# Double-buffering the projection weights and gate sigmoids in the merge stage, with preparation moved one tile ahead on ScalarE and VectorE

A Trainium2 kernel in raw Bass, reviewed for correctness before it was run.

## The reference

~~~python
import math
import jax, jax.numpy as jnp
from jax import lax
import numpy as np
D_MODEL = 1024
BATCH = 1
SEQ = 2048
DEPTH = 1
HEAD_DIM = 64
A_HEADS = 8
B_HEADS = 8
B_KV_HEADS = 2
IDX_HEADS = 4
IDX_DIM = 64
TOPK_MAX = 256
WINDOW = 128
BLOCK = 128
N_BUCKETS = 32
MAX_DISTANCE = 128
D_FF = 3072
CONV_W = 3
LN_EPS = 1e-5
ALPHA = (2 * DEPTH) ** 0.25
BETA = (8 * DEPTH) ** -0.25
A_Q = A_HEADS * HEAD_DIM
A_KV = HEAD_DIM
IDX_Q = IDX_HEADS * IDX_DIM
IDX_K = IDX_DIM
IDX_W = IDX_HEADS
B_Q = B_HEADS * HEAD_DIM
B_KV = B_KV_HEADS * HEAD_DIM
GATE = 2 * D_MODEL
IN_SIZES = (A_Q, A_KV, A_KV, IDX_Q, IDX_K, IDX_W, B_Q, B_KV, B_KV, GATE)
IN_VALUE_SLOTS = (2, 8)
D_IN = sum(IN_SIZES)
SPLIT_POINTS = tuple(int(c) for c in np.cumsum(IN_SIZES)[:-1])
kernel_name = "hybrid_dsa_swa_sink_gated_deepnorm"
def layer_norm(x, g, b):
    xf = x.astype(jnp.float32)
    mu = jnp.mean(xf, axis=-1, keepdims=True)
    var = jnp.mean(jnp.square(xf - mu), axis=-1, keepdims=True)
    return ((xf - mu) * lax.rsqrt(var + LN_EPS)).astype(x.dtype) * g + b
def t5_bucket(dist):
    max_exact = N_BUCKETS // 2
    d = jnp.maximum(dist, 0)
    df = jnp.maximum(d, 1).astype(jnp.float32)
    large = max_exact + (jnp.log(df / max_exact) / math.log(MAX_DISTANCE / max_exact)
                         * (N_BUCKETS - max_exact)).astype(jnp.int32)
    large = jnp.minimum(large, N_BUCKETS - 1)
    return jnp.where(d < max_exact, d, large)
def sparse_attention(q, k, v, qi, ki, wi, bias_a):
    bsz, s_len = q.shape[0], q.shape[1]
    topk = min(TOPK_MAX, s_len // 4)
    n_blk = s_len // BLOCK
    key_pos = jnp.arange(s_len, dtype=jnp.int32)
    scale = HEAD_DIM ** -0.5
    gather = jax.vmap(lambda t, idx: t[idx])
    def block(n):
        start = n * BLOCK
        qb = lax.dynamic_slice_in_dim(q, start, BLOCK, axis=1)
        qib = lax.dynamic_slice_in_dim(qi, start, BLOCK, axis=1)
        wib = lax.dynamic_slice_in_dim(wi, start, BLOCK, axis=1)
        q_pos = start + jnp.arange(BLOCK, dtype=jnp.int32)
        dots = jnp.einsum('bqhd,bkd->bqhk', qib, ki, preferred_element_type=jnp.float32)
        score = jnp.einsum('bqh,bqhk->bqk', wib.astype(jnp.float32), jax.nn.relu(dots))
        causal = key_pos[None, :] <= q_pos[:, None]
        score = jnp.where(causal[None], score, -jnp.inf)
        _, sel = lax.top_k(score, topk)
        valid = sel <= q_pos[None, :, None]
        kg = gather(k, sel)
        vg = gather(v, sel)
        logits = jnp.einsum('bqhd,bqkd->bhqk', qb, kg,
                            preferred_element_type=jnp.float32) * scale
        bias = bias_a[t5_bucket(q_pos[None, :, None] - sel)]
        logits = logits + jnp.transpose(bias, (0, 3, 1, 2)).astype(jnp.float32)
        logits = jnp.where(valid[:, None], logits, -jnp.inf)
        p = jax.nn.softmax(logits, axis=-1)
        return jnp.einsum('bhqk,bqkd->bqhd', p.astype(v.dtype), vg)
    out = lax.map(block, jnp.arange(n_blk, dtype=jnp.int32))
    return jnp.transpose(out, (1, 0, 2, 3, 4)).reshape(bsz, s_len, A_HEADS * HEAD_DIM)
def sliding_window_attention(q, k, v, sinks, bias_b):
    bsz, s_len = q.shape[0], q.shape[1]
    n_blk = s_len // BLOCK
    grp = B_HEADS // B_KV_HEADS
    scale = HEAD_DIM ** -0.5
    qb = q.reshape(bsz, n_blk, BLOCK, B_KV_HEADS, grp, HEAD_DIM)
    def band(t):
        tp = jnp.pad(t, ((0, 0), (BLOCK, 0), (0, 0), (0, 0)))
        tb = tp.reshape(bsz, n_blk + 1, BLOCK, B_KV_HEADS, HEAD_DIM)
        return jnp.concatenate([tb[:, :-1], tb[:, 1:]], axis=2)
    kb, vb = band(k), band(v)
    logits = jnp.einsum('bnqhgd,bnkhd->bnhgqk', qb, kb,
                        preferred_element_type=jnp.float32) * scale
    i = jnp.arange(BLOCK, dtype=jnp.int32)[:, None]
    j = jnp.arange(2 * BLOCK, dtype=jnp.int32)[None, :]
    dist = i + BLOCK - j
    bias = bias_b[t5_bucket(dist)]
    bias = jnp.transpose(bias, (2, 0, 1)).reshape(B_KV_HEADS, grp, BLOCK, 2 * BLOCK)
    key_pos = jnp.arange(n_blk, dtype=jnp.int32)[:, None, None] * BLOCK - BLOCK + j[None]
    mask = (dist >= 0)[None] & (dist < WINDOW)[None] & (key_pos >= 0)
    logits = jnp.where(mask[None, :, None, None], logits + bias.astype(jnp.float32), -jnp.inf)
    sink = sinks.astype(jnp.float32).reshape(B_KV_HEADS, grp)[None, None, :, :, None, None]
    m = jnp.maximum(jnp.max(logits, axis=-1, keepdims=True), sink)
    e = jnp.exp(logits - m)
    p = e / (jnp.sum(e, axis=-1, keepdims=True) + jnp.exp(sink - m))
    o = jnp.einsum('bnhgqk,bnkhd->bnqhgd', p.astype(v.dtype), vb)
    return o.reshape(bsz, s_len, B_HEADS * HEAD_DIM)
def token_mixer(x, w_in, w_pa, w_pb, w_o, sinks, rel_bias):
    bsz, s_len, _ = x.shape
    z = x @ w_in
    qa, ka, va, qi, ki, wi, qb, kb, vb, gate = jnp.split(z, SPLIT_POINTS, axis=-1)
    wi = wi * (IDX_HEADS ** -0.5 * IDX_DIM ** -0.5)
    ya = sparse_attention(qa.reshape(bsz, s_len, A_HEADS, HEAD_DIM), ka, va,
                          qi.reshape(bsz, s_len, IDX_HEADS, IDX_DIM), ki, wi,
                          rel_bias[:, :A_HEADS])
    yb = sliding_window_attention(qb.reshape(bsz, s_len, B_HEADS, HEAD_DIM),
                                  kb.reshape(bsz, s_len, B_KV_HEADS, HEAD_DIM),
                                  vb.reshape(bsz, s_len, B_KV_HEADS, HEAD_DIM),
                                  sinks, rel_bias[:, A_HEADS:])
    g = jax.nn.sigmoid(gate)
    merged = g[..., :D_MODEL] * (ya @ w_pa) + g[..., D_MODEL:] * (yb @ w_pb)
    return merged @ w_o
def conv_ffn(x, w_up, conv_w, conv_b, w_down):
    s_len = x.shape[1]
    u = x @ w_up
    up = jnp.pad(u, ((0, 0), (CONV_W - 1, 0), (0, 0)))
    c = conv_b + sum(up[:, j:j + s_len] * conv_w[j] for j in range(CONV_W))
    gte, val = c[..., :D_FF], c[..., D_FF:]
    return (jax.nn.gelu(gte) * val) @ w_down
def setup_inputs(seed: int = 0) -> dict:
    key = jax.random.key(seed)
    ks = jax.random.split(key, 16)
    f32 = jnp.float32
    nrm = lambda k, shape, s: jax.random.normal(k, shape, f32) * s
    col_scale = jnp.concatenate([
        jnp.full((n,), BETA if idx in IN_VALUE_SLOTS else 1.0, f32)
        for idx, n in enumerate(IN_SIZES)])
    return {
        "x": nrm(ks[0], (BATCH, SEQ, D_MODEL), 1.0),
        "w_in": nrm(ks[1], (DEPTH, D_MODEL, D_IN), D_MODEL ** -0.5) * col_scale,
        "w_pa": nrm(ks[2], (DEPTH, A_Q, D_MODEL), A_Q ** -0.5 * BETA),
        "w_pb": nrm(ks[3], (DEPTH, B_Q, D_MODEL), B_Q ** -0.5 * BETA),
        "w_o": nrm(ks[4], (DEPTH, D_MODEL, D_MODEL), D_MODEL ** -0.5 * BETA),
        "attn_sinks": nrm(ks[5], (DEPTH, B_HEADS), 0.5),
        "rel_bias": nrm(ks[6], (N_BUCKETS, A_HEADS + B_HEADS), 0.5),
        "ln1_g": 1.0 + nrm(ks[7], (DEPTH, D_MODEL), 0.02),
        "ln1_b": nrm(ks[8], (DEPTH, D_MODEL), 0.02),
        "w_up": nrm(ks[9], (DEPTH, D_MODEL, 2 * D_FF), D_MODEL ** -0.5 * BETA),
        "conv_w": nrm(ks[10], (DEPTH, CONV_W, 2 * D_FF), CONV_W ** -0.5),
        "conv_b": nrm(ks[11], (DEPTH, 2 * D_FF), 0.02),
        "w_down": nrm(ks[12], (DEPTH, D_FF, D_MODEL), D_FF ** -0.5 * BETA),
        "ln2_g": 1.0 + nrm(ks[13], (DEPTH, D_MODEL), 0.02),
        "ln2_b": nrm(ks[14], (DEPTH, D_MODEL), 0.02),
    }
def reference(x, w_in, w_pa, w_pb, w_o, attn_sinks, rel_bias, ln1_g, ln1_b,
              w_up, conv_w, conv_b, w_down, ln2_g, ln2_b):
    for l in range(DEPTH):
        mix = token_mixer(x, w_in[l], w_pa[l], w_pb[l], w_o[l], attn_sinks[l], rel_bias)
        x = layer_norm(ALPHA * x + mix, ln1_g[l], ln1_b[l])
        ffn = conv_ffn(x, w_up[l], conv_w[l], conv_b[l], w_down[l])
        x = layer_norm(ALPHA * x + ffn, ln2_g[l], ln2_b[l])
    return x
_drawn_inputs = setup_inputs
def setup_inputs(seed=0):
    import zlib
    import numpy as np
    out = dict(_drawn_inputs(seed))
    spreads = {}
    factors = {'w_pa': 4.281,
     'w_pb': 3.557,
     'w_o': 2.741,
     'attn_sinks': 29.528,
     'rel_bias': 7.048,
     'ln1_g': 7.754,
     'ln1_b': 8.184,
     'conv_b': 8.0,
     'ln2_g': 7.512,
     'ln2_b': 7.876}
    for name, (base, spread) in spreads.items():
        noise = np.random.default_rng([zlib.crc32(name.encode()), seed]).standard_normal(out[name].shape)
        drawn = base * np.exp(spread * noise) if base else spread * noise
        out[name] = __import__('jax').numpy.asarray(drawn.astype(out[name].dtype))
    for name, factor in factors.items():
        out[name] = (out[name] * factor).astype(out[name].dtype)
    return out
~~~

## The kernel before

This version passed the check below.

Parts that the change does not touch are left out, as marked.

~~~python
from contextlib import ExitStack
import concourse.bass as bass
from concourse import mybir
ALU = mybir.AluOpType
ACT = mybir.ActivationFunctionType
AX = mybir.AxisListType
F32 = mybir.dt.float32
F32R = mybir.dt.float32r
BF16 = mybir.dt.bfloat16
I32 = mybir.dt.int32
P = 128
SEQ, DM, DH = 2048, 1024, 64
NB = SEQ // P
KT = DM // P
HEADS = 8
QW = HEADS * P
IDX_HEADS, TOPK, WINDOW = 4, 256, 128
NBUCKET, MAXDIST = 32, 128
DFF = 3072
FT = DFF // P
ALPHA = 2.0 ** 0.25
EPS = 1e-5
SCALE = DH ** -0.5
C_QA, C_KA, C_QI, C_KI, C_WI, C_QB, C_KB, C_VB, C_G = 0, 512, 640, 896, 960, 964, 1476, 1604, 1732
D_IN = C_G + 2 * DM
NEG = -1.0e30
LOW = -3.0e38
CH = 512
NCH = SEQ // CH
BAND = 384
class Stage:
# ... lines 32 to 41 left out
    def sb(self, name, shape, dt):
        return self.ctx.enter_context(self.nc.sbuf_tensor(f"{self.name}_{name}", shape, dt))
    def ps(self, name, shape, dt=F32):
        return self.ctx.enter_context(self.nc.psum_tensor(f"{self.name}_{name}", shape, dt))
    def sem(self, name):
        self.sems.append(self.nc.alloc_semaphore(f"{self.name}_{name}"))
# ... lines 48 to 88 left out
def stage_project(nc, x, w_in, zt, xhi, xlo, ident):
    with Stage(nc, "prj") as s:
        RX = 3
# ... lines 92 to 102 left out
        G = 2 * NB
# ... lines 104 to 155 left out
        def _(dve):
# ... lines 157 to 162 left out
            dve.wait_ge(whid, 1)
            dve.tensor_tensor(wlo[:], wraw[:], f32(whi[:]), ALU.subtract).then_inc(wlod, 1)
def stage_index(nc, zt, score, ident):
    with Stage(nc, "idx") as s:
# ... lines 167 to 180 left out
        FIRST = TOPK // P
# ... lines 182 to 203 left out
        def _(act):
            for i in range(IDX_HEADS + 1):
                act.wait_ge(ld, 32 * (i + 1))
                act.activation(qst[:, i, :] if i < IDX_HEADS else khh[:], raw[:], ACT.Copy).then_inc(rd, 1)
            for i, (n, c, w) in enumerate(work):
                for h in range(IDX_HEADS):
# ... lines 210 to 214 left out
        def _(dve):
            for i in range(IDX_HEADS):
                dve.wait_ge(rd, i + 1)
                dve.tensor_tensor(qst[DH:P, i, :], raw[DH:P], f32(qst[DH:P, i, :]), ALU.subtract).then_inc(sub, 1)
            dve.wait_ge(rd, IDX_HEADS + 1)
            dve.tensor_tensor(klo[:], raw[0:DH], f32(khh[0:DH]), ALU.subtract).then_inc(sub, 1)
            dve.wait_ge(trs, 1)
            dve.tensor_scalar(wi[:], dots[:, 0, 0:NB * IDX_HEADS].rearrange("p (n h) -> p n h", n=NB),
                              IDX_HEADS ** -0.5 * DH ** -0.5, None, ALU.mult).then_inc(wiv, 1)
            dve.wait_ge(wiv, 1)
            dve.wait_ge(trid, 1)
            links = 0
            link = s.sem("link")
            for i, (n, c, w) in enumerate(work):
# ... lines 229 to 245 left out
                if diag:
                    dve.wait_ge(link, links)
                    dve.tensor_tensor(sc[:, i % 2, w - P:w], sc[:, i % 2, w - P:w], tri[:], ALU.add).then_inc(ac, 1)
        @block.tensor
        def _(pe):
# ... lines 251 to 264 left out
def stage_select(nc, w_in, zt, score, mask, xhi, xlo):
    with Stage(nc, "sel") as s:
# ... lines 267 to 276 left out
        TURNS = 31
        GM = max(len(g) for g in groups)
        WIDE = max(sum((n + 1) * P for n in g) for g in groups)
# ... lines 280 to 292 left out
        STEPS = [len(b) + 5 for b in groups]
# ... lines 294 to 322 left out
        def _(act):
# ... lines 324 to 326 left out
            def split(t):
                act.wait_ge(ldw[t % 2], 16 * (t // 2 + 1))
                if t >= 2:
                    act.wait_ge(mm, NCH * (t - 1))
                act.activation(whi[:, t % 2], wraw[:, t % 2], ACT.Copy).then_inc(whid, 1)
            load(0)
            load(1)
            split(0)
            def evacuate(t, c):
# ... lines 336 to 342 left out
                if t and c == 0:
                    act.wait_ge(st, 16 * t)
                act.activation(out[:, c, :], acc[:, 4 * (t % 2) + c, :], ACT.Copy).then_inc(ev, 1)
                if c == NCH - 1:
                    act.wait_ge(ev, NCH * (t + 1))
                    act.dma_start(zt[tiles[t]:tiles[t] + P, :], out[:].rearrange("p c f -> p (c f)")).then_inc(st, 16)
            n_sg = 0
            def count(g, t):
                nonlocal n_sg
                act.wait_ge(dv, base[g] + STEPS[g] * t + 1)
                for i in range(len(groups[g]) - on_act[g], len(groups[g])):
# ... lines 354 to 357 left out
                    act.activation(junk[:, 0:w], src, ACT.Sign, scale=-1.0, bias=cand[:, i:i + 1].bitcast(F32),
                                   accum_out=signs[:]).then_inc(sg, 1)
                    n_sg += 1
                    act.wait_ge(sg, n_sg)
                    act.activation(cnt[:, i:i + 1], signs[:], ACT.Copy, scale=-0.5, bias=w / 2.0).then_inc(ac, 1)
            for _, is_count, a, b in due:
                if is_count:
# ... lines 365 to 371 left out
        def _(pool):
            for _, g, t in sorted(low + [(at + 2.0, g, 0) for at, g in ends]):
                if g < 0:
                    pool.wait_ge(whid, t + 1)
                    pool.tensor_tensor(wlo[:, t % 2], wraw[:, t % 2], f32(whi[:, t % 2]), ALU.subtract).then_inc(wlod, 1)
                    continue
                m, na = len(groups[g]), on_act[g]
                pool.wait_ge(dv, base[g] + TURNS * STEPS[g])
                pool.tensor_tensor(thr[:, 0:m], thr[:, 0:m], neg1[:, 0:m], ALU.add).then_inc(adj, 1)
                pool.wait_ge(dv, base[g] + TURNS * STEPS[g] + na + 1)
                pool.tensor_tensor(thr[:, m - na:m], thr[:, m - na:m], up1[:, m - na:m], ALU.add).then_inc(adj, 1)
        @block.tensor
        def _(pe):
# ... lines 385 to 394 left out
        def _(dve):
# ... lines 396 to 401 left out
            for g, blocks in enumerate(groups):
# ... lines 403 to 423 left out
                with dve.Fori(0, TURNS) as r:
# ... lines 425 to 427 left out
                    for i, n in enumerate(blocks[:m - na]):
# ... lines 429 to 431 left out
                        dve.tensor_scalar((gt, eq)[i % 2][:, 0:w], scs[:, off[i]:off[i] + w], cand[:, i:i + 1].bitcast(F32), 0.0,
                                          ALU.is_ge, ALU.add, accum_out=cnt[:, i:i + 1]).then_inc(dv, 1)
                    dve.wait_ge(dv, v0 + 1 + m - na)
                    dve.wait_ge(ac, r * na + (turns_before[g] + na))
                    dve.scalar_tensor_tensor(ok[:, 0:m], cnt[:, 0:m], TOPK - 0.5, neg[:, 0:m], ALU.is_ge, ALU.not_equal).then_inc(dv, 1 + na)
                    dve.wait_ge(dv, v0 + 2 + m)
                    dve.tensor_scalar(okm[:, 0:m], ok[:, 0:m], -1.0, None, ALU.mult).then_inc(dv, 1)
                    dve.wait_ge(dv, v0 + 3 + m)
                    dve.scalar_tensor_tensor(thr[:, 0:m], okm[:, 0:m], bit[:, 0:1], thr[:, 0:m], ALU.bitwise_and, ALU.bitwise_or).then_inc(dv, 1)
# ... lines 441 to 454 left out
                for i, n in enumerate(blocks):
# ... lines 456 to 467 left out
                    if n_st:
                        dve.wait_ge(stm, n_st)
                    dve.tensor_scalar(msk[:, 0:w], sel[:, 0:w], -1.0, -NEG, ALU.add, ALU.mult).then_inc(mkd, 1)
                    n_st += 16
def stage_attend(nc, kind, zt, mask, bands, sinks, yt, ident):
    with Stage(nc, f"att{kind}") as s:
        KV = 1 + kind
        AHEAD = 1 + kind
        NQ = AHEAD + 1
        C_Q = C_QB if kind else C_QA
        KROW = [C_KB, C_KB + DH] if kind else [C_KA]
        VROW = C_VB if kind else C_KA
# ... lines 480 to 489 left out
        PS = 3 - kind
# ... lines 491 to 514 left out
        S = {n: s.sem(n) for n in names}
# ... lines 516 to 588 left out
        def _(pool):
# ... lines 590 to 597 left out
            for n in range(NB):
                pool.wait_ge(S["ovr"], 4 * (n + 1))
                pool.wait_ge(S["rc"], n + 1)
                pool.tensor_tensor(y[:], y[:], den[:], ALU.mult).then_inc(S["yd"], 1)
                pool.wait_ge(S["yd"], n + 1)
                pool.dma_start(yt[kind, :, n * P:(n + 1) * P].rearrange("(a p) q -> p a q", p=P), y[:]).then_inc(S["sty"], 16)
            pool.wait_ge(S["sty"], 16 * NB)
        @block.scalar
        def _(act):
            for i in range(KV):
                act.wait_ge(S["ld"], 32 * (i + 1))
                act.activation(khh[:, i, :], flat, ACT.Copy).then_inc(S["rnd"], 1)
            for t in range(4):
                act.wait_ge(S["tp"], t + 1)
                src = banks[:, t * CH:(t + 1) * CH].rearrange("p (n c) -> p n c", n=4)
                for g in range(KV):
                    c = g * DH if kind else DH
                    act.activation(vhi[:, g, 4 * t:4 * t + 4, 0:DH], src[:, :, c:c + DH], ACT.Copy).then_inc(S["tpe"], 1)
            act.wait_ge(S["ld"], 32 * KV + 16 + 32)
            act.activation(bhi[:].rearrange("p a b -> p (a b)"), flat, ACT.Copy).then_inc(S["rnd"], 1)
            act.wait_ge(S["ld"], 32 * KV + 16 + 32 + 16)
            act.activation(bq[:].rearrange("p a b -> p (a b)"), flat, ACT.Copy).then_inc(S["bdone"], 1)
            def queries(n):
                act.wait_ge(S[f"lq{n % 2}"], 32 * (n // 2 + 1))
                if n >= NQ:
                    act.wait_ge(S["std"], first_step[n - NQ + 1])
                act.activation(qst[:, n % NQ, :], raw[:, n % 2, :], ACT.Copy, scale=SCALE).then_inc(S["qr"], 1)
                act.activation(q2[0:DH, n % NQ, :], raw[0:DH, n % 2, :], ACT.Copy, scale=SCALE).then_inc(S["qr"], 1)
            def exponential(n, i):
                k = first_step[n] + i
                act.wait_ge(S["std"], k + 1)
                if k >= PS:
                    act.wait_ge(S["pv"], k - PS + 1)
                    act.wait_ge(S["pl"], k - PS + 1)
                act.activation(pf[:, k % PS, :], stp[:, k % 2, :], ACT.Exp).then_inc(S["ex"], 1)
                act.wait_ge(S["ex"], k + 1)
                act.activation(phi[:, k % PS, :], pf[:, k % PS, :], ACT.Copy).then_inc(S["ph"], 1)
                if kind and i == len(keys[n]) - 1:
                    act.wait_ge(S["sa"], n + 1)
                    act.activation(aux[DH:P, :], aux[DH:P, :], ACT.Exp).then_inc(S["es"], 1)
            act.wait_ge(S["bdone"], 2)
            for op, n, x in plan:
# ... lines 640 to 643 left out
                elif op == "max":
                    act.wait_ge(S["nm"], n + 1)
                    act.activation(q2[DH:P, n % NQ, :], sq[DH:P].rearrange("p a b -> p (a b)"), ACT.Copy).then_inc(S["q2d"], 1)
        @block.vector
        def _(dve):
            dve.wait_ge(S["c0"], 1)
            for i in range(KV):
                dve.wait_ge(S["rnd"], i + 1)
                dve.tensor_tensor(klo[0:DH, i, :], flat[0:DH], f32(khh[0:DH, i, :]), ALU.subtract).then_inc(S["kdone"], 1)
            for t in range(4):
                src = banks[:, t * CH:(t + 1) * CH].rearrange("p (n c) -> p n c", n=4)
                for g in range(KV):
                    c = g * DH if kind else DH
                    dve.wait_ge(S["tpe"], KV * (t + 1))
                    dve.tensor_tensor(vlo[:, g, 4 * t:4 * t + 4, 0:DH], src[:, :, c:c + DH], f32(vhi[:, g, 4 * t:4 * t + 4, 0:DH]),
                                      ALU.subtract).then_inc(S["vdone"], 1)
            dve.wait_ge(S["rnd"], KV + 1)
            dve.tensor_tensor(blo[:].rearrange("p a b -> p (a b)"), flat, f32(bhi[:].rearrange("p a b -> p (a b)")),
                              ALU.subtract).then_inc(S["bdone"], 1)
            dve.tensor_copy(idb[:], ident[:]).then_inc(S["cst"], 1)
            dve.tensor_copy(idr[:], ident[:]).then_inc(S["cst"], 1)
            dve.tensor_scalar(nid[:], ident[:], -1.0, None, ALU.mult).then_inc(S["cst"], 1)
            dve.tensor_copy(irep[:].rearrange("p (a b) -> p a b", a=4),
                            ident[:].rearrange("p (a b) -> p a b", a=1).broadcast_to([P, 4, P])).then_inc(S["cst"], 1)
# ... lines 668 to 694 left out
            def negmax(n):
# ... lines 696 to 702 left out
                dve.tensor_tensor(dg[:].rearrange("p (h q) -> p h q", h=HEADS),
                                  nid[:].rearrange("p (o q) -> p o q", o=1).broadcast_to([P, HEADS, P]),
                                  mm8[:].rearrange("p (h o) -> p h o", o=1).broadcast_to([P, HEADS, P]),
                                  ALU.mult).then_inc(S["dgd"], 1)
            def low_part(n, i):
                k = first_step[n] + i
                if kind and i == len(keys[n]) - 1:
# ... lines 710 to 712 left out
                    dve.tensor_tensor(aux[DH:P].rearrange("p (h q) -> p h q", h=HEADS),
                                      f32(q2[DH:P, n % NQ, :]).rearrange("p (h q) -> p h q", h=HEADS),
                                      snk[DH:P].rearrange("p (h o) -> p h o", o=1).broadcast_to([DH, HEADS, P]),
                                      ALU.add).then_inc(S["sa"], 1)
                dve.wait_ge(S["ph"], k + 1)
                if k >= PS:
                    dve.wait_ge(S["pv"], k - PS + 1)
                dve.tensor_tensor(plo[:, k % PS, :], pf[:, k % PS, :], f32(phi[:, k % PS, :]), ALU.subtract).then_inc(S["pl"], 1)
            def finish(n):
                dve.wait_ge(S["pv"], first_step[n + 1])
# ... lines 723 to 728 left out
                for e in range(2):
                    rows = slice(e * DH, (e + 1) * DH)
                    if kind:
                        dve.tensor_tensor(den[rows], oe[DH:P, :, e, :], ae[:, :, e, :], ALU.add).then_inc(S["ovr"], 1)
                    else:
                        dve.tensor_copy(den[rows], oe[DH:P, :, e, :]).then_inc(S["ovr"], 1)
# ... lines 735 to 738 left out
            for op, n, x in plan:
                if op == "logits" and n == 0 and x == 0:
                    low_part(0, 0)
                if op == "q":
                    dve.wait_ge(S["qr"], 2 * (n + 1))
                    dve.scalar_tensor_tensor(qst[DH:P, n % NQ, :], raw[DH:P, n % 2, :], SCALE, f32(qst[DH:P, n % NQ, :]),
                                             ALU.mult, ALU.subtract).then_inc(S["qd"], 1)
                elif op == "top":
                    maxima(n, x)
# ... lines 748 to 758 left out
        def _(pe):
# ... lines 760 to 814 left out
                    cols = slice(g * CH, (g + 1) * CH)
                    pe.matmul(o, khh[:, ks, j * P:(j + 1) * P], qst[:, n % NQ, cols], start=True, stop=False)
                    last = pe.matmul(o, klo[0:DH + 1, ks, j * P:(j + 1) * P], q2[0:DH + 1, n % NQ, cols], start=False,
                                     stop=near is None and not masked)
                    if masked:
                        m = msk[:, n % 3, j * P:(j + 1) * P] if n >= 2 else cm[:, P:2 * P]
                        last = pe.matmul(o, m, irep[:], start=False, stop=near is None)
                    if near is not None:
                        pe.matmul(o, idr[:], bhi[:, near, cols], start=False, stop=False)
                        last = pe.matmul(o, idr[:], blo[:, near, cols], start=False, stop=True)
                last.then_inc(S["std"], 1)
            def values(n, i):
                j = keys[n][i]
                k = first_step[n] + i
                first, final = i == 0, i == len(keys[n]) - 1
                pe.wait_ge(S["ph"], k + 1)
                pe.wait_ge(S["pl"], k + 1)
                if first and n:
                    pe.wait_ge(S["ovr"], 4 * n)
                for g in range(2):
                    cols = slice(g * CH, (g + 1) * CH)
                    v1, v2 = vhi[:, g * kind, j, :], vlo[:, g * kind, j, :]
                    pe.matmul(ov[:, cols], v1, phi[:, k % PS, cols], start=first, stop=False)
                    pe.matmul(ov[:, cols], v1, plo[:, k % PS, cols], start=False, stop=False)
                    last = pe.matmul(ov[:, cols], v2, phi[:, k % PS, cols], start=False, stop=final)
                last.then_inc(S["pv"], 1)
            for op, n, x in plan:
                if op == "top":
                    dots(n, x)
                elif op == "max":
                    spread(n)
                elif op == "logits":
                    logits(n, x)
                elif op == "values":
                    values(n, x)
def stage_merge(nc, x, zt, yt, w_pa, w_pb, w_o, ln_g, ln_b, x1):
    with Stage(nc, "mrg") as s:
        NQ, TQ = 4, CH
        wor = s.sb("wor", [P, KT, P], F32)
        woh = s.sb("woh", [P, KT, DM], F32R)
        wol = s.sb("wol", [P, KT, DM], F32R)
        yr = s.sb("yr", [P, 2, 4, TQ], F32)
        yh = s.sb("yh", [P, 2, 4, TQ], F32R)
        yl = s.sb("yl", [P, 2, 4, TQ], F32R)
        pr = s.sb("pr", [P, 2, 4, P], F32)
        ph = s.sb("ph", [P, 2, 4, P], F32R)
        pl = s.sb("pl", [P, 2, 4, P], F32R)
        gr = s.sb("gr", [P, 2, TQ], F32)
        sg = s.sb("sg", [P, 2, TQ], F32)
        mf = s.sb("mf", [P, TQ], F32)
        mh = s.sb("mh", [P, KT, TQ], F32R)
        ml = s.sb("ml", [P, KT, TQ], F32R)
        xr = s.sb("xr", [P, 2, DM], F32)
        r = s.sb("r", [P, DM], F32)
        o = s.sb("o", [P, DM], F32)
        gb = s.sb("gb", [P, 2, DM], F32)
        stat = s.sb("stat", [P, 2, 6], F32)
        mv = s.sb("mv", [P, 2], F32)
        rstd = s.sb("rstd", [P, 1], F32)
        mhalf = s.sb("mhalf", [P, 1], F32)
        pab = s.ps("pab", [P, 2, 2, CH])
        mix = s.ps("mix", [P, 2, DM])
        names = ("wl", "wr", "ws", "yld", "yr", "ys", "pld", "pr", "ps", "gl", "sgd", "ab", "mu", "md", "mr", "ms",
                 "xl0", "xl1", "mo", "rd", "dvl", "gbl", "mhd", "pw", "od", "st", "gd")
        S = {n: s.sem(n) for n in names}
        block = s.block()
        @block.sync
        def _(sp):
            for i, v in enumerate((ln_g, ln_b)):
                sp.dma_start(gb[:, i, :], v.broadcast_to([P, DM])).then_inc(S["gbl"], 16)
            for q in range(NQ):
                for a in range(2):
                    if q:
                        sp.wait_ge(S["ys"], 2 * (q - 1) + a + 1)
                    sp.dma_start(yr[:, a], yt[a, :, q * TQ:(q + 1) * TQ].rearrange("(k p) t -> p k t", p=P)).then_inc(S["yld"], 16)
                for m in range(KT):
                    u = q * KT + m
                    if u:
                        sp.wait_ge(S["ps"], u)
                    for a, w in enumerate((w_pa, w_pb)):
                        sp.dma_start(pr[:, a], w[:, m * P:(m + 1) * P].rearrange("(k p) f -> p k f", p=P)).then_inc(S["pld"], 16)
                    if u:
                        sp.wait_ge(S["sgd"], u)
                    for a in range(2):
                        r0 = C_G + a * DM + m * P
                        sp.dma_start(gr[:, a, :], zt[r0:r0 + P, q * TQ:(q + 1) * TQ]).then_inc(S["gl"], 16)
                    if q == 0:
                        if m:
                            sp.wait_ge(S["ws"], m)
                        sp.dma_start(wor[:], w_o[:, m * P:(m + 1) * P].rearrange("(k p) f -> p k f", p=P)).then_inc(S["wl"], 16)
                for t in range(4):
                    v = 4 * q + t
                    if v >= 2:
                        sp.wait_ge(S["rd"], v - 1)
                    sp.dma_start(xr[:, v % 2, :], x[v * P:(v + 1) * P, :]).then_inc(S[f"xl{v % 2}"], 16)
                    if v:
                        sp.wait_ge(S["od"], v)
                        sp.dma_start(x1[(v - 1) * P:v * P, :], o[:]).then_inc(S["st"], 16)
            sp.wait_ge(S["od"], NB)
            sp.dma_start(x1[(NB - 1) * P:NB * P, :], o[:]).then_inc(S["st"], 16)
            sp.wait_ge(S["st"], 16 * NB)
        @block.scalar
        def _(act):
            for q in range(NQ):
                act.wait_ge(S["yld"], 32 * (q + 1))
                if q:
                    act.wait_ge(S["ab"], KT * q)
                for a in range(2):
                    act.activation(yh[:, a], yr[:, a], ACT.Copy).then_inc(S["yr"], 1)
                for m in range(KT):
                    u = q * KT + m
                    act.wait_ge(S["pld"], 32 * (u + 1))
                    if u:
                        act.wait_ge(S["ab"], u)
                    act.activation(ph[:], pr[:], ACT.Copy).then_inc(S["pr"], 1)
                    act.wait_ge(S["gl"], 32 * (u + 1))
                    if u:
                        act.wait_ge(S["mu"], 2 * u)
                    act.activation(sg[:], gr[:], ACT.Sigmoid).then_inc(S["sgd"], 1)
                    if q == 0:
                        act.wait_ge(S["wl"], 16 * (m + 1))
                        act.activation(woh[:, :, m * P:(m + 1) * P], wor[:], ACT.Copy).then_inc(S["wr"], 1)
                    act.wait_ge(S["md"], u + 1)
                    if q and m == 0:
                        act.wait_ge(S["mo"], 4 * q)
                    act.activation(mh[:, m, :], mf[:], ACT.Copy).then_inc(S["mr"], 1)
        @block.vector
        def _(dve):
            links = 0
            def link(ins):
                nonlocal links
                links += 1
                ins.then_inc(S["dvl"], 1)
                dve.wait_ge(S["dvl"], links)
            dve.memset(mhalf[:], -0.5).then_inc(S["mhd"], 1)
            dve.wait_ge(S["gbl"], 32)
            for q in range(NQ):
                for a in range(2):
                    dve.wait_ge(S["yr"], 2 * q + a + 1)
                    dve.tensor_tensor(yl[:, a], yr[:, a], f32(yh[:, a]), ALU.subtract).then_inc(S["ys"], 1)
                for m in range(KT):
                    u = q * KT + m
                    dve.wait_ge(S["pr"], u + 1)
                    dve.tensor_tensor(pl[:], pr[:], f32(ph[:]), ALU.subtract).then_inc(S["ps"], 1)
                    if q == 0:
                        dve.wait_ge(S["wr"], m + 1)
                        dve.tensor_tensor(wol[:, :, m * P:(m + 1) * P], wor[:], f32(woh[:, :, m * P:(m + 1) * P]),
                                          ALU.subtract).then_inc(S["ws"], 1)
                    dve.wait_ge(S["ab"], u + 1)
                    dve.wait_ge(S["sgd"], u + 1)
                    for a in range(2):
                        dve.tensor_tensor(sg[:, a, :], pab[:, u % 2, a, :], sg[:, a, :], ALU.mult).then_inc(S["gd"], 1)
                    dve.wait_ge(S["gd"], 2 * (u + 1))
                    dve.tensor_tensor(mf[:], sg[:, 0, :], sg[:, 1, :], ALU.add).then_inc(S["md"], 1)
                    dve.wait_ge(S["mr"], u + 1)
                    dve.tensor_tensor(ml[:, m, :], mf[:], f32(mh[:, m, :]), ALU.subtract).then_inc(S["mu"], 2)
                for t in range(4):
                    v = 4 * q + t
                    dve.wait_ge(S["mo"], v + 1)
                    dve.wait_ge(S[f"xl{v % 2}"], 16 * (v // 2 + 1))
                    dve.scalar_tensor_tensor(r[:], xr[:, v % 2, :], ALPHA, mix[:, v % 2, :], ALU.mult, ALU.add).then_inc(S["rd"], 1)
                    dve.wait_ge(S["rd"], v + 1)
                    for i in range(2):
                        last = dve.bn_stats(stat[:, i, :], r[:, i * CH:(i + 1) * CH])
                    link(last)
                    link(dve.bn_aggr(mv[:], stat[:]))
                    dve.tensor_scalar(mv[:, 1:2], mv[:, 1:2], EPS, None, ALU.add).then_inc(S["ms"], 1)
                    dve.wait_ge(S["pw"], v + 1)
                    link(dve.tensor_scalar(r[:], r[:], mv[:, 0:1], rstd[:], ALU.subtract, ALU.mult))
                    link(dve.tensor_tensor(r[:], r[:], gb[:, 0, :], ALU.mult))
                    if v:
                        dve.wait_ge(S["st"], 16 * v)
                    dve.tensor_tensor(o[:], r[:], gb[:, 1, :], ALU.add).then_inc(S["od"], 1)
                    dve.wait_ge(S["od"], v + 1)
        @block.gpsimd
        def _(pool):
            pool.wait_ge(S["mhd"], 1)
            for v in range(NB):
                pool.wait_ge(S["ms"], v + 1)
                pool.tensor_tensor(rstd[:], mv[:, 1:2], mhalf[:], ALU.pow).then_inc(S["pw"], 1)
        @block.tensor
        def _(pe):
            for q in range(NQ):
                pe.wait_ge(S["ys"], 2 * (q + 1))
                for m in range(KT):
                    u = q * KT + m
                    pe.wait_ge(S["ps"], u + 1)
                    if u >= 2:
                        pe.wait_ge(S["md"], u - 1)
                    for a in range(2):
                        for k in range(4):
                            last = split3(pe, pab[:, u % 2, a, :], ph[:, a, k, :], pl[:, a, k, :], yh[:, a, k, :], yl[:, a, k, :],
                                          k == 0, k == 3)
                    last.then_inc(S["ab"], 1)
                if q == 0:
                    pe.wait_ge(S["ws"], KT)
                pe.wait_ge(S["mu"], 2 * KT * (q + 1))
                for t in range(4):
                    v = 4 * q + t
                    if v >= 2:
                        pe.wait_ge(S["rd"], v - 1)
                    for c in range(2):
                        for k in range(KT):
                            last = split3(pe, mix[:, v % 2, c * CH:(c + 1) * CH], mh[:, k, t * P:(t + 1) * P],
                                          ml[:, k, t * P:(t + 1) * P], woh[:, k, c * CH:(c + 1) * CH],
                                          wol[:, k, c * CH:(c + 1) * CH], k == 0, k == KT - 1)
                    last.then_inc(S["mo"], 1)
def stage_ffn(nc, x1, w_up, conv_w, conv_b, w_down, ln_g, ln_b, ident, out):
    with Stage(nc, "ffn") as s:
        NH, TH = 2, SEQ // 2
        TB = TH // P
        G, R = 2, 3
        NS = FT
        xh = s.sb("xh", [P, KT, TH], F32R)
        xl = s.sb("xl", [P, KT, TH], F32R)
        acc = s.sb("acc", [P, TB, DM], F32)
        hh = s.sb("hh", [P, R, TH], F32R)
        hl = s.sb("hl", [P, R, TH], F32R)
        dr = s.sb("dr", [P, DM], F32)
        dh = s.sb("dh", [P, G, DM], F32R)
        dl = s.sb("dl", [P, G, DM], F32R)
        ur = s.sb("ur", [P, 2, KT, P], F32)
        uh = s.sb("uh", [P, 2, KT, P], F32R)
        ul = s.sb("ul", [P, 2, KT, P], F32R)
        u = s.sb("u", [P, 2, TH + 2], F32)
        c = s.sb("c", [P, 2, TH], F32)
        halo = s.sb("halo", [P, 2, NS, 2], F32)
        cw = s.sb("cw", [P, 3, 2, NS], F32)
        cb = s.sb("cb", [P, 2, NS], F32)
        gb = s.sb("gb", [P, 2, DM], F32)
        stat = s.sb("stat", [P, 2, 6], F32)
        mv = s.sb("mv", [P, 2], F32)
        rstd = s.sb("rstd", [P, 1], F32)
        mhalf = s.sb("mhalf", [P, 1], F32)
        up = s.ps("up", [P, 2, TH])
        dn = s.ps("dn", [P, 2, DM])
        names = ("ax", "tr", "xhd", "xld", "cl", "ul0", "ul1", "uhd", "uld", "dld", "dhd", "dsd", "um", "ue", "cv", "cl1",
                 "ge", "hm", "hr", "hs", "dm", "da", "dvl", "mhd", "ms", "pw", "od", "st", "z0")
        S = {n: s.sem(n) for n in names}
        block = s.block()
        NG = NS // G
# ... lines 1056 to 1094 left out
        def _(act):
            def up_weights(k, a):
                act.wait_ge(S[f"ul{a}"], 16 * (k + 1))
                act.activation(uh[:, a], ur[:, a], ACT.Copy).then_inc(S["uhd"], 1)
            up_weights(0, 0)
            up_weights(0, 1)
            for hf in range(NH):
                for g in range(2 * TB):
                    b, half = g // 2, g % 2
                    act.wait_ge(S["tr"], hf * 2 * TB + g + 1)
                    act.activation(xh[:, 4 * half:4 * half + 4, b * P:(b + 1) * P],
                                   dn[:].rearrange("p a b -> p (a b)")[:, (g % 4) * CH:(g % 4 + 1) * CH].rearrange("p (j f) -> p j f", j=4),
                                   ACT.Copy).then_inc(S["xhd"], 1)
                for t in range(NS):
                    k = hf * NS + t
                    for a in range(2):
                        act.wait_ge(S["um"], 2 * k + a + 1)
                        act.wait_ge(S["cl1"], 2 * k + a + 1)
                        act.activation(u[:, a, 2:TH + 2], up[:, a, :], ACT.Copy).then_inc(S["ue"], 1)
                        if k + 1 < NH * NS:
                            up_weights(k + 1, a)
# ... lines 1116 to 1118 left out
                    if k >= R:
                        act.wait_ge(S["dm"], TB * ((k - R) // G + 1))
                    act.activation(hh[:, k % R, :], c[:, 0, :], ACT.Copy).then_inc(S["hr"], 1)
                    act.wait_ge(S["dld"], 16 * (k + 1))
                    if k // G:
                        act.wait_ge(S["dm"], TB * (k // G))
                    act.activation(dh[:, t % G, :], dr[:], ACT.Copy).then_inc(S["dhd"], 1)
        @block.vector
        def _(dve):
# ... lines 1128 to 1133 left out
            def add_down(j, hf):
                for b in range(TB):
                    v = j * TB + b
                    dve.wait_ge(S["dm"], v + 1)
                    dve.tensor_tensor(acc[:, b, :], dn[:, v % 2, :], acc[:, b, :], ALU.add).then_inc(S["da"], 1)
            def up_weights(k, a):
                dve.wait_ge(S["uhd"], 2 * k + a + 1)
                dve.tensor_tensor(ul[:, a], ur[:, a], f32(uh[:, a]), ALU.subtract).then_inc(S["uld"], 1)
            dve.memset(mhalf[:], -0.5).then_inc(S["mhd"], 1)
            up_weights(0, 0)
            up_weights(0, 1)
            dve.wait_ge(S["cl"], 96)
            for hf in range(NH):
                for g in range(2 * TB):
# ... lines 1148 to 1150 left out
                    dve.tensor_tensor(xl[:, 4 * half:4 * half + 4, b * P:(b + 1) * P],
                                      dn[:].rearrange("p a b -> p (a b)")[:, (g % 4) * CH:(g % 4 + 1) * CH].rearrange("p (j f) -> p j f", j=4),
                                      f32(dst), ALU.subtract).then_inc(S["xld"], 1)
                dve.wait_ge(S["tr"], (hf + 1) * 2 * TB)
                link(dve.tensor_scalar(acc[:], acc[:], ALPHA, None, ALU.mult))
                for t in range(NS):
# ... lines 1157 to 1162 left out
                    for a in range(2):
# ... lines 1164 to 1172 left out
                        dve.scalar_tensor_tensor(c[:, a, :], u[:, a, 2:TH + 2], cw[:, 2, a, t:t + 1], c[:, a, :], ALU.mult,
                                                 ALU.add).then_inc(S["cv"], 1)
                    dve.wait_ge(S["ge"], k + 1)
                    dve.wait_ge(S["cv"], 2 * k + 2)
                    dve.tensor_tensor(c[:, 0, :], c[:, 0, :], c[:, 1, :], ALU.mult).then_inc(S["hm"], 1)
                    dve.wait_ge(S["hr"], k + 1)
                    dve.tensor_tensor(hl[:, k % R, :], c[:, 0, :], f32(hh[:, k % R, :]), ALU.subtract).then_inc(S["hs"], 1)
                    if t % G == 0 and t:
                        add_down(hf * NG + t // G - 1, hf)
                    dve.wait_ge(S["dhd"], k + 1)
                    dve.tensor_tensor(dl[:, t % G, :], dr[:], f32(dh[:, t % G, :]), ALU.subtract).then_inc(S["dsd"], 1)
                add_down(hf * NG + NG - 1, hf)
                for b in range(TB):
# ... lines 1186 to 1190 left out
                    link(dve.bn_aggr(mv[:], stat[:]))
                    dve.tensor_scalar(mv[:, 1:2], mv[:, 1:2], EPS, None, ALU.add).then_inc(S["ms"], 1)
                    dve.wait_ge(S["pw"], v + 1)
                    link(dve.tensor_scalar(acc[:, b, :], acc[:, b, :], mv[:, 0:1], rstd[:], ALU.subtract, ALU.mult))
                    link(dve.tensor_tensor(acc[:, b, :], acc[:, b, :], gb[:, 0, :], ALU.mult))
                    dve.tensor_tensor(acc[:, b, :], acc[:, b, :], gb[:, 1, :], ALU.add).then_inc(S["od"], 1)
                    dve.wait_ge(S["od"], v + 1)
        @block.gpsimd
# ... lines 1199 to 1249 left out
def build(nc, x, w_in, w_pa, w_pb, w_o, attn_sinks, rel_bias, ln1_g, ln1_b, w_up, conv_w, conv_b, w_down, ln2_g, ln2_b,
          onehot, out):
    zt = nc.dram_tensor("zt", (D_IN, SEQ), F32).ap()
    score = nc.dram_tensor("score", (NB, P, SEQ), F32).ap()
    mask = nc.dram_tensor("mask", (NB, P, SEQ), BF16).ap()
    bands = nc.dram_tensor("bands", (2, 16, P, BAND), F32).ap()
    yt = nc.dram_tensor("yt", (2, HEADS * DH, SEQ), F32).ap()
    x1 = nc.dram_tensor("x1", (SEQ, DM), F32).ap()
    with nc.sbuf_tensor("ident", [P, P], F32) as ident, nc.sbuf_tensor("zero", [P, P], F32) as zero:
        with nc.semaphore("idz") as idz, nc.semaphore("idd") as idd, nc.Block() as block:
# ... lines 1260 to 1267 left out
        with nc.sbuf_tensor("xhi", [P, KT, SEQ], F32R) as xhi, nc.sbuf_tensor("xlo", [P, KT, SEQ], F32R) as xlo:
# ... lines 1269 to 1293 left out
_INS = ["x", "w_in", "w_pa", "w_pb", "w_o", "attn_sinks", "rel_bias", "ln1_g", "ln1_b", "w_up", "conv_w", "conv_b",
        "w_down", "ln2_g", "ln2_b"]
def kernel(**inputs):
# ... lines 1297 to 1302 left out
    for name in _INS:
        a = _np.ascontiguousarray(inputs[name])
        arrays[f"in_{name}_dram"] = a
        args.append(nc.dram_tensor(f"in_{name}_dram", a.shape, _mybir.dt.from_np(a.dtype), kind="ExternalInput").ap())
    arrays["in_onehot_dram"] = _onehot()
    args.append(nc.dram_tensor("in_onehot_dram", (65, 2, BAND), F32, kind="ExternalInput").ap())
    out = nc.dram_tensor("out_0_dram", (1, SEQ, DM), F32, kind="ExternalOutput").ap()
# ... lines 1310 to 1313 left out
~~~

## The change

The merge stage walks 32 tiles (4 token quarters of 8 output-column tiles), projecting both attention outputs and multiplying them by sigmoid gates. The change gives `ph`, `pl` and `sg` two slots each. A `weights(u + 1)` step on ScalarE and VectorE then prepares the next tile's rounded weights, residual weights and gates before the current tile's product is combined. TensorE should then find its operands ready and start tile u+1 while VectorE finishes tile u.

~~~diff
--- before.py
+++ after.py
@@ -856,12 +856,12 @@
         yr = s.sb("yr", [P, 2, 4, TQ], F32)
         yh = s.sb("yh", [P, 2, 4, TQ], F32R)
         yl = s.sb("yl", [P, 2, 4, TQ], F32R)
         pr = s.sb("pr", [P, 2, 4, P], F32)
-        ph = s.sb("ph", [P, 2, 4, P], F32R)
-        pl = s.sb("pl", [P, 2, 4, P], F32R)
+        ph = s.sb("ph", [P, 2, 2, 4, P], F32R)
+        pl = s.sb("pl", [P, 2, 2, 4, P], F32R)
         gr = s.sb("gr", [P, 2, TQ], F32)
-        sg = s.sb("sg", [P, 2, TQ], F32)
+        sg = s.sb("sg", [P, 2, 2, TQ], F32)
         mf = s.sb("mf", [P, TQ], F32)
         mh = s.sb("mh", [P, KT, TQ], F32R)
         ml = s.sb("ml", [P, KT, TQ], F32R)
         xr = s.sb("xr", [P, 2, DM], F32)
@@ -914,27 +914,32 @@
             sp.dma_start(x1[(NB - 1) * P:NB * P, :], o[:]).then_inc(S["st"], 16)
             sp.wait_ge(S["st"], 16 * NB)
         @block.scalar
         def _(act):
+            def weights(u):
+                act.wait_ge(S["pld"], 32 * (u + 1))
+                if u >= 2:
+                    act.wait_ge(S["ab"], u - 1)
+                act.activation(ph[:, u % 2], pr[:], ACT.Copy).then_inc(S["pr"], 1)
+                act.wait_ge(S["gl"], 32 * (u + 1))
+                if u >= 2:
+                    act.wait_ge(S["md"], u - 1)
+                act.activation(sg[:, u % 2], gr[:], ACT.Sigmoid).then_inc(S["sgd"], 1)
             for q in range(NQ):
                 act.wait_ge(S["yld"], 32 * (q + 1))
                 if q:
                     act.wait_ge(S["ab"], KT * q)
                 for a in range(2):
                     act.activation(yh[:, a], yr[:, a], ACT.Copy).then_inc(S["yr"], 1)
                 for m in range(KT):
                     u = q * KT + m
-                    act.wait_ge(S["pld"], 32 * (u + 1))
-                    if u:
-                        act.wait_ge(S["ab"], u)
-                    act.activation(ph[:], pr[:], ACT.Copy).then_inc(S["pr"], 1)
-                    act.wait_ge(S["gl"], 32 * (u + 1))
-                    if u:
-                        act.wait_ge(S["mu"], 2 * u)
-                    act.activation(sg[:], gr[:], ACT.Sigmoid).then_inc(S["sgd"], 1)
+                    if u == 0:
+                        weights(0)
                     if q == 0:
                         act.wait_ge(S["wl"], 16 * (m + 1))
                         act.activation(woh[:, :, m * P:(m + 1) * P], wor[:], ACT.Copy).then_inc(S["wr"], 1)
+                    if u + 1 < NQ * KT:
+                        weights(u + 1)
                     act.wait_ge(S["md"], u + 1)
                     if q and m == 0:
                         act.wait_ge(S["mo"], 4 * q)
                     act.activation(mh[:, m, :], mf[:], ACT.Copy).then_inc(S["mr"], 1)
@@ -945,28 +950,33 @@
                 nonlocal links
                 links += 1
                 ins.then_inc(S["dvl"], 1)
                 dve.wait_ge(S["dvl"], links)
+            def weights(u):
+                dve.wait_ge(S["pr"], u + 1)
+                dve.tensor_tensor(pl[:, u % 2], pr[:], f32(ph[:, u % 2]), ALU.subtract).then_inc(S["ps"], 1)
             dve.memset(mhalf[:], -0.5).then_inc(S["mhd"], 1)
             dve.wait_ge(S["gbl"], 32)
             for q in range(NQ):
                 for a in range(2):
                     dve.wait_ge(S["yr"], 2 * q + a + 1)
                     dve.tensor_tensor(yl[:, a], yr[:, a], f32(yh[:, a]), ALU.subtract).then_inc(S["ys"], 1)
                 for m in range(KT):
                     u = q * KT + m
-                    dve.wait_ge(S["pr"], u + 1)
-                    dve.tensor_tensor(pl[:], pr[:], f32(ph[:]), ALU.subtract).then_inc(S["ps"], 1)
+                    if u == 0:
+                        weights(0)
                     if q == 0:
                         dve.wait_ge(S["wr"], m + 1)
                         dve.tensor_tensor(wol[:, :, m * P:(m + 1) * P], wor[:], f32(woh[:, :, m * P:(m + 1) * P]),
                                           ALU.subtract).then_inc(S["ws"], 1)
+                    if u + 1 < NQ * KT:
+                        weights(u + 1)
                     dve.wait_ge(S["ab"], u + 1)
                     dve.wait_ge(S["sgd"], u + 1)
                     for a in range(2):
-                        dve.tensor_tensor(sg[:, a, :], pab[:, u % 2, a, :], sg[:, a, :], ALU.mult).then_inc(S["gd"], 1)
+                        dve.tensor_tensor(sg[:, u % 2, a, :], pab[:, u % 2, a, :], sg[:, u % 2, a, :], ALU.mult).then_inc(S["gd"], 1)
                     dve.wait_ge(S["gd"], 2 * (u + 1))
-                    dve.tensor_tensor(mf[:], sg[:, 0, :], sg[:, 1, :], ALU.add).then_inc(S["md"], 1)
+                    dve.tensor_tensor(mf[:], sg[:, u % 2, 0, :], sg[:, u % 2, 1, :], ALU.add).then_inc(S["md"], 1)
                     dve.wait_ge(S["mr"], u + 1)
                     dve.tensor_tensor(ml[:, m, :], mf[:], f32(mh[:, m, :]), ALU.subtract).then_inc(S["mu"], 2)
                 for t in range(4):
                     v = 4 * q + t
@@ -1002,9 +1012,9 @@
                     if u >= 2:
                         pe.wait_ge(S["md"], u - 1)
                     for a in range(2):
                         for k in range(4):
-                            last = split3(pe, pab[:, u % 2, a, :], ph[:, a, k, :], pl[:, a, k, :], yh[:, a, k, :], yl[:, a, k, :],
+                            last = split3(pe, pab[:, u % 2, a, :], ph[:, u % 2, a, k, :], pl[:, u % 2, a, k, :], yh[:, a, k, :], yl[:, a, k, :],
                                           k == 0, k == 3)
                     last.then_inc(S["ab"], 1)
                 if q == 0:
                     pe.wait_ge(S["ws"], KT)
~~~

## The check

The check is the build for the chip, then a run in the instruction-level simulator with its race detector on. The run must end, and the outputs must be finite and agree with the reference within bounds. The ways it can end:

A. it passes
B. a data race: two accesses to the same memory (SBUF, PSUM or DRAM) that nothing orders, a PSUM bank conflict among them
C. a semaphore race: a wait that different increments can meet, or an increment or clear that is not ordered with a wait and can change what the wait sees
D. deadlock or hang: instructions wait on each other for ever, whether the build finds the cycle, the simulator stops, or the run times out
E. NaN or inf turns up in an output or on the way
F. wrong values: finite, but they differ from the reference by more than the check allows
G. a read of memory that was never written or still holds another tile's data, or an access out of bounds
H. the build refuses the kernel: no space, an operand or instruction that the hardware rules do not allow, or a check of the builder such as low-precision accumulation
I. the chip stops the program with an error

## The review, before the run

**SBUF space.** The new slots add 4 KiB each to `ph`, `pl` and `sg`. The stage's tensors sum to 211,008 bytes per partition. With `ident` and `zero` (512 bytes each) that is 212,032, against about 208 KiB (212,992) usable according to the Trainium skill's SBUF page. It is tight but fits, with some risk if unseen allocations or padding add up.

**Slot reuse of `ph`.** ScalarE writes `ph[:, u % 2]` after `act.wait_ge(S["ab"], u - 1)`, so TensorE has finished tile u-2. Safe.

**Slot reuse of `pl`.** VectorE writes `pl[:, u % 2]` after `pr >= u + 1`, which follows that same `ab` wait. Safe.

**Slot reuse of `sg`.** The sigmoid waits `md >= u - 1`, so the add that read tile u-2's slot is done. Safe.

**Single-buffered `pr` and `gr`.** SP refills `pr` after `ps >= u`, which covers ScalarE's read too because `ps` follows `pr`. It refills `gr` after `sgd >= u`. Safe.

**`pab`, `mf`, `wor`.** Their waits are unchanged: `md >= u - 1`, `mr >= u + 1` and `ws >= m`. Safe.

**Shapes and numerics.** `ph[:, u % 2]` has `pr`'s shape, and TensorE indexes the same slot. The arithmetic is unchanged.

**Prefetch inside a quarter.** For u = 0, ScalarE runs `weights(0)`, then `woh`, then `weights(1)`. SP loads tile 1 once `ps` is 1, and VectorE's own `weights(0)` supplies that. At u = 1, `weights(2)` needs `ab >= 1` and `md >= 1`, both available. Tiles 0 to 6 advance.

**Prefetch across a quarter boundary.** This is the place that deserves the least trust. The guard is only `if u + 1 < NQ * KT`, so at q = 0, m = 7, u = 7 ScalarE calls `weights(8)`. It waits for `pld >= 32 * 9 = 288`.

SP has issued the weight DMAs for tiles 0 to 7 only, so `pld` stops at 256. Tile 8's loads come in SP's q = 1 iteration, after the q = 0 trailing `for t in range(4)` loop. At v = 1 that loop executes `sp.wait_ge(S["od"], v)`, which needs `od >= 1`.

The chain behind `od` is:

- `od` is raised by VectorE's layer-norm loop, which needs `mo >= 1`.
- TensorE raises `mo` only after `pe.wait_ge(S["mu"], 2 * KT * (q + 1))`, that is `mu >= 16`.
- `mu` reaches 16 only when VectorE finishes tile 7, after `mr >= 8`.
- ScalarE's eighth `mr` is the `mh[:, 7, :]` copy, which sits after `weights(8)` in its program order.

The cycle closes: ScalarE waits for SP, SP for VectorE's layer norm, that for TensorE's mix, and that for ScalarE's eighth `mh`. VectorE is also caught directly. At u = 7 its own `weights(8)` waits for `pr >= 9` before tile 7's multiplies, while `pr` stays at 8.

The stuck state can be written out:

| Engine | Waiting for | Value held |
|---|---|---|
| SP | `od >= 1` | 0 |
| ScalarE | `pld >= 288` | 256 |
| VectorE | `pr >= 9` | 8 |
| TensorE | `mu >= 16` | 14 |
| GpSimd | `ms >= 1` | 0 |

TensorE does finish tile 7's projection, because `ps` is 8 and `md` is 7, so `ab` reaches 8. That frees nobody. No DMA in flight can raise `od` or `pld`.

The version before does not close this cycle. There ScalarE asked for tile 8's `pld` at the top of u = 8, after the eighth `mh` copy, so the mix and layer norm of q = 0 could run and release SP. Nothing on SP's side moved when the request was hoisted. Prefetching across the boundary would need SP to issue tile 8's `pr` and `gr` loads before the `od` waits, or the prefetch to stop at m = KT - 1.

No unordered access was found on tiles 0 to 7 that would be reported before the stall.

Chances: A 2%, B 2%, C 1%, D 90%, E 0%, F 1%, G 0%, H 4%, I 0%.

Forecast: D.

## The result

The version deadlocked.

~~~text
DeadlockException: Deadlock detected!
simulate(): machine quiescent with 53 timeline(s) still parked — deadlock:
  core 0 I-15796: parked on SemWait { wait: SyncWait { sync_type: semaphore, id: 126, ant_name: Some("mrg_od"), wait_mode: sem_ge_imm, wait_value: Some(1), wait_reg: None }, receive_overhead_ns: 0 }
  core 0 I-16092: parked on SemWait { wait: SyncWait { sync_type: semaphore, id: 108, ant_name: Some("mrg_pld"), wait_mode: sem_ge_imm, wait_value: Some(288), wait_reg: None }, receive_overhead_ns: 4 }
  core 0 I-16397: parked on SemWait { wait: SyncWait { sync_type: semaphore, id: 109, ant_name: Some("mrg_pr"), wait_mode: sem_ge_imm, wait_value: Some(9), wait_reg: None }, receive_overhead_ns: 7 }
  core 0 I-16399: parked on DeviceAcquire { device: Engine { engine: DVE, component: WAIT_STAGE }, role: OTHER, parts: DeviceParts { mask: 65535, mode: 0 } }
  core 0 I-16947: parked on SemWait { wait: SyncWait { sync_type: semaphore, id: 117, ant_name: Some("mrg_ms"), wait_mode: sem_ge_imm, wait_value: Some(1), wait_reg: None }, receive_overhead_ns: 35 }
  core 0 I-16949: parked on DeviceAcquire { device: Engine { engine: Pool, component: WAIT_STAGE }, role: OTHER, parts: DeviceParts { mask: 65535, mode: 0 } }
  core 0 I-16951: parked on DeviceAcquire { device: Engine { engine: Pool, component: WAIT_STAGE }, role: OTHER, parts: DeviceParts { mask: 65535, mode: 0 } }
  core 0 I-16953: parked on DeviceAcquire { device: Engine { engine: Pool, component: WAIT_STAGE }, role: OTHER, parts: DeviceParts { mask: 65535, mode: 0 } }
  core 0 I-16955: parked on DeviceAcquire { device: Engine { engine: Pool, component: WAIT_STAGE }, role: OTHER, parts: DeviceParts { mask: 65535, mode: 0 } }
  core 0 I-16957: parked on DeviceAcquire { device: Engine { engine: Pool, component: WAIT_STAGE }, role: OTHER, parts: DeviceParts { mask: 65535, mode: 0 } }
  core 0 I-16959: parked on DeviceAcquire { device: Engine { engine: Pool, component: WAIT_STAGE }, role: OTHER, parts: DeviceParts { mask: 65535, mode: 0 } }
  core 0 I-16961: parked on DeviceAcquire { device: Engine { engine: Pool, component: WAIT_STAGE }, role: OTHER, parts: DeviceParts { mask: 65535, mode: 0 } }
  core 0 I-16963: parked on DeviceAcquire { device: Engine { engine: Pool, component: WAIT_STAGE }, role: OTHER, parts: DeviceParts { mask: 65535, mode: 0 } }
  core 0 I-16971: parked on DeviceAcquire { device: Engine { engine: Pool, component: ISSUE_QUEUE }, role: OTHER, parts: DeviceParts { mask: 65535, mode: 0 } }
  core 0 I-17189: pa
~~~

## The repair

A later version passed the same check. Against the failing version:

~~~diff
--- before.py
+++ after.py
@@ -874,40 +874,46 @@
         mhalf = s.sb("mhalf", [P, 1], F32)
         pab = s.ps("pab", [P, 2, 2, CH])
         mix = s.ps("mix", [P, 2, DM])
         names = ("wl", "wr", "ws", "yld", "yr", "ys", "pld", "pr", "ps", "gl", "sgd", "ab", "mu", "md", "mr", "ms",
                  "xl0", "xl1", "mo", "rd", "dvl", "gbl", "mhd", "pw", "od", "st", "gd")
         S = {n: s.sem(n) for n in names}
         block = s.block()
         @block.sync
         def _(sp):
+            def load(u):
+                q, m = u // KT, u % KT
+                if u:
+                    sp.wait_ge(S["ps"], u)
+                for a, w in enumerate((w_pa, w_pb)):
+                    sp.dma_start(pr[:, a], w[:, m * P:(m + 1) * P].rearrange("(k p) f -> p k f", p=P)).then_inc(S["pld"], 16)
+                if u:
+                    sp.wait_ge(S["sgd"], u)
+                for a in range(2):
+                    r0 = C_G + a * DM + m * P
+                    sp.dma_start(gr[:, a, :], zt[r0:r0 + P, q * TQ:(q + 1) * TQ]).then_inc(S["gl"], 16)
             for i, v in enumerate((ln_g, ln_b)):
                 sp.dma_start(gb[:, i, :], v.broadcast_to([P, DM])).then_inc(S["gbl"], 16)
             for q in range(NQ):
                 for a in range(2):
                     if q:
                         sp.wait_ge(S["ys"], 2 * (q - 1) + a + 1)
                     sp.dma_start(yr[:, a], yt[a, :, q * TQ:(q + 1) * TQ].rearrange("(k p) t -> p k t", p=P)).then_inc(S["yld"], 16)
                 for m in range(KT):
                     u = q * KT + m
-                    if u:
-                        sp.wait_ge(S["ps"], u)
-                    for a, w in enumerate((w_pa, w_pb)):
-                        sp.dma_start(pr[:, a], w[:, m * P:(m + 1) * P].rearrange("(k p) f -> p k f", p=P)).then_inc(S["pld"], 16)
-                    if u:
-                        sp.wait_ge(S["sgd"], u)
-                    for a in range(2):
-                        r0 = C_G + a * DM + m * P
-                        sp.dma_start(gr[:, a, :], zt[r0:r0 + P, q * TQ:(q + 1) * TQ]).then_inc(S["gl"], 16)
+                    if m or q == 0:
+                        load(u)
                     if q == 0:
                         if m:
                             sp.wait_ge(S["ws"], m)
                         sp.dma_start(wor[:], w_o[:, m * P:(m + 1) * P].rearrange("(k p) f -> p k f", p=P)).then_inc(S["wl"], 16)
+                if q + 1 < NQ:
+                    load((q + 1) * KT)
                 for t in range(4):
                     v = 4 * q + t
                     if v >= 2:
                         sp.wait_ge(S["rd"], v - 1)
                     sp.dma_start(xr[:, v % 2, :], x[v * P:(v + 1) * P, :]).then_inc(S[f"xl{v % 2}"], 16)
                     if v:
                         sp.wait_ge(S["od"], v)
                         sp.dma_start(x1[(v - 1) * P:v * P, :], o[:]).then_inc(S["st"], 16)
             sp.wait_ge(S["od"], NB)
~~~

## Which parts matter

Each of these was run through the same check:

- only the part of the repair at lines 883 to 883 (from `for i, v in enumerate((ln_g, ln_b)):`) of the failing version: deadlocked, as before
- the repair without its part at lines 892 to 900 (from `if u:`) of the failing version: failed with a data race ("RaceCondition: Single-core race (core 0) / WRITE(mrg_pr) without proper synchronization with prior op WRITE(mrg_pr) that updates mrg_pld to 304, but this WRITE only waited on mrg_pld >= 288 since its last clear or decrement (469 increments before that are not counted). Both are SDMA packets (numbered per (queue, engine) ring, over the whole run, in the order their producers registered them): prior is packets on HWDGE queue of SP (qSPDynamicHW) engines 0,1,2,3,4,5,6,7,8,9,10,11,12,13,14,15 (#253 on engine 0); current is packets on HWDGE queue of SP (qSPDy")
- the repair without its part at lines 905 to 905 (from `for t in range(4):`) of the failing version: deadlocked, as before

## Why

**The fault.** The two hoisted calls, `if u + 1 < NQ * KT:` followed by `weights(u + 1)` on ScalarE and on VectorE, also run at the last tile of the first quarter. There u = 7 and they ask for tile 8. SP's order of loads was left unchanged.

**Code order on each engine at the first boundary.**

- SP issues the loads of tiles 0 to 7, then runs `for t in range(4):`. At v = 1 it executes `sp.wait_ge(S["od"], v)`. Tile 8's loads come later, in the q = 1 trip.
- ScalarE at m = 7 makes its `woh` copy, then runs `weights(8)`, and only then the `mh[:, m, :]` copy that raises `mr` to 8.
- VectorE at m = 7 does its `wol` subtract, then `weights(8)`, then tile 7's multiplies, add and `mu`. The layer norm that raises `od` comes after those.
- TensorE runs tile 7's projection, then `pe.wait_ge(S["mu"], 2 * KT * (q + 1))`, then the matmuls that raise `mo`.

**The arithmetic.** Each tile adds 32 to `pld`, so eight tiles give 256. `weights(8)` waits for 32 * 9 = 288, which matches the message's `mrg_pld` at 288. ScalarE has raised `pr` eight times, and VectorE waits for 9, which matches `mrg_pr` at 9.

`mrg_od` at 1 is SP's wait. VectorE also has a wait for that value, but it stands behind the `pr` wait. GpSimd waits for the first `ms`, which comes from the same layer norm.

So ScalarE waits for SP's later loads, SP waits for VectorE's later `od`, and VectorE waits for ScalarE's `pr`. The VectorE call closes a cycle by itself too, because `od` stands behind it. TensorE's wait is not in the printed text, which is cut off; the code puts it at `mu >= 16`.

**What the repair does.** The lines that free the machine are `if q + 1 < NQ:` and `load((q + 1) * KT)`, placed before the `t` loop. `load(8)` needs `ps >= 8` and `sgd >= 8`. Both come from `weights(7)`, which runs at u = 6. The loads therefore go out before SP reaches the `od` wait, and both `weights(8)` calls can finish. This cures the order itself; it does not merely quiet the check.

**The runs of parts.**

- With the helper definition alone, nothing calls it, and the kernel deadlocked.
- Without the early call, it deadlocked as before. Under `if m or q == 0:` tile 8 then has no load at all.
- With the early call but the old inline loads kept, it got past the first boundary and failed with a race on `mrg_pr`.

The race follows from a count. 304 is 16 * 19. Tiles 0 to 7 issue 16 weight DMAs and the early load issues two more, up to 288. The nineteenth is therefore the first half of a second load of tile 8, which SP can reach only after its `od` waits.

VectorE's `ps` for tile 8 proves only `pld >= 288`, so the next refill of `pr` does not know that the duplicate has landed. The replacement under `if m or q == 0:` is needed to prevent that double load. It does not break the deadlock.

**Unrelated lines.** The two-slot `ph`, `pl` and `sg` and their `u % 2` indices stand unchanged in the passing version.

**Not settled.** Stopping the prefetch at m = KT - 1 and calling `weights(u)` at the start of the next quarter should also break the cycle; not run. The speed of either version is not shown.

## On a chip

The kernel would hang on a chip as well: the waits for `pld` 288, `pr` 9 and `od` 1 depend on one another whatever the timing. This rests on the code's semaphore counts and on the Trainium skill's page "Debugging Trainium Hangs", which names an unsatisfiable set of semaphore waits as one cause of a hang; no chip run is shown.

## The review in hindsight

The review was right, and it named the same waits that the tool printed: `od >= 1`, `pld >= 288`, `pr >= 9` and `ms >= 1`.

The deciding step was to trace u = 7 apart from the steady trips: "The guard is only `if u + 1 < NQ * KT`, so at q = 0, m = 7, u = 7 ScalarE calls `weights(8)`." It then looked up where SP issues tile 8's loads and what SP must pass first. It also saw that VectorE's call is caught separately.

Its finding that the stage fits in SBUF also held up, since the build reached the simulator. The values it listed as held, and TensorE's wait for `mu >= 16`, follow from the code but are not in the printed text.

Its first remedy, issuing tile 8's loads before the `od` waits, is the one the repair uses. It did not spell out that the old issue point must then give those loads up, and the run that kept both raced.

## What to carry to other kernels

When a consumer's request is moved one trip earlier, check the first and last trip of every enclosing loop, and find where the producer issues that item in its own program order. If the producer must first pass a wait that depends on work after the hoisted request, the engines deadlock however many slots the buffers have. When the producer's issue is moved to match, remove it from its old place: here the run that issued it twice failed with a race on the single-buffered `pr`.
